# A change to a kernel

A Trainium2 kernel in raw Bass. Each change is traced through the code before it is run; then its result is given, and at the end why.

## The inputs

From the reference program:

~~~python
D_MODEL = 1024
BATCH = 1
SEQ = 512
DEPTH = 2
CHUNK = 64
Q_BLOCK = 128
HEAD_DIM = 64
A_HEADS = D_MODEL // HEAD_DIM
A_KV_HEADS = 4
IDX_HEADS = 8
IDX_DIM = 64
TOPK_MAX = 256
B_HEADS = D_MODEL // HEAD_DIM
D_FF = 4 * D_MODEL
ROPE_THETA = 10000.0
EPS = 1e-6
N_A = DEPTH // 2
N_B = DEPTH - N_A
A_Q = A_HEADS * HEAD_DIM
A_KV = A_KV_HEADS * HEAD_DIM
A_QI = IDX_HEADS * IDX_DIM
A_IN = A_Q + 2 * A_KV + A_QI + IDX_DIM + IDX_HEADS
A_SPLITS = [A_Q, A_Q + A_KV, A_Q + 2 * A_KV, A_Q + 2 * A_KV + A_QI, A_Q + 2 * A_KV + A_QI + IDX_DIM]
B_QK = B_HEADS * HEAD_DIM
B_KV_IN = 2 * B_QK + B_HEADS
N_MIXERS = 2
N_ATTN_LAYERS = (DEPTH + N_MIXERS - 1) // N_MIXERS
N_GMLP_LAYERS = DEPTH // N_MIXERS
N_HEADS = D_MODEL // HEAD_DIM
N_KV_HEADS = N_HEADS // 4
KV_GROUP = N_HEADS // N_KV_HEADS
Q_WIDTH = N_HEADS * HEAD_DIM
KV_WIDTH = N_KV_HEADS * HEAD_DIM
QKV_WIDTH = Q_WIDTH + 2 * KV_WIDTH
ROPE_PAIRS_AXIS = HEAD_DIM // 4
GRID_W = 64
GMLP_FFN = 6 * D_MODEL
N_MOD = 6
def setup_inputs(seed=0):
    out = dict(first_inputs(seed))
    for name, value in second_inputs(seed + 1).items():
        if name != "x":
            out[name + "_2"] = value
    return out
def setup_inputs(seed=0):
    import zlib
    import numpy as np
    out = dict(_drawn_inputs(seed))
    spreads = {}
    factors = {'g_attn_a': 3.299,
     'g_kv': 8.0,
     'g_attn_b': 8.0,
     'g_mlp': 4.682,
     'g_final': 5.289,
     'norm1_g_2': 2.997,
     'attn_q_norm_g_2': 8.0,
     'attn_k_norm_g_2': 8.0,
     'gmlp_b_in_2': 63.414,
     'gmlp_ln_g_2': 40.637,
     'gmlp_ln_b_2': 200.0,
     'gmlp_b_s_2': 43.427,
     'norm2_g_2': 8.0}
    for name, (base, spread) in spreads.items():
        noise = np.random.default_rng([zlib.crc32(name.encode()), seed]).standard_normal(out[name].shape)
        drawn = base * np.exp(spread * noise) if base else spread * noise
        out[name] = __import__('jax').numpy.asarray(drawn.astype(out[name].dtype))
    for name, factor in factors.items():
        out[name] = (out[name] * factor).astype(out[name].dtype)
    return out
~~~

## The kernel

This version passes the check below. Parts that the changes do not touch are left out, as marked.

~~~python
from contextlib import ExitStack
import numpy as np
import concourse.bass as bass
from concourse import mybir
ALU = mybir.AluOpType
ACT_F = mybir.ActivationFunctionType
F32 = mybir.dt.float32
F32R = mybir.dt.float32r
P = 128
S = 512
D = 1024
NT = S // P
KC = D // P
UC = 256
# ... lines 15 to 20 left out
class Gemm:
    def __init__(self, unit, tile, widths, by_token):
        self.unit, self.tile, self.widths, self.by_token = unit, tile, widths, by_token
        self.tiles_of = [NT if by_token else -(-k // P) for k in widths]
        self.tiles = sum(self.tiles_of)
        self.end = tile + self.tiles
def gemm_table():
    order = [("qi", 256, 0), ("ki", 72, 0), ("qj", 256, 0), ("qa", 1024, 0), ("ka", 256, 0), ("va", 256, 1), ("oa", D, 0)]
# ... lines 29 to 31 left out
    order += [("kc", 256, 0), ("qc", D, 0), ("vc", 256, 1), ("oc", D, 0)] + mlp(2) + [("gv", 3072, 1)]
# ... lines 33 to 43 left out
GEMM, UNIT_END = gemm_table()
# ... lines 45 to 49 left out
def fill_base(f):
    before = FILLS[:FILLS.index(f)]
    shared = sum(x in SHARED for x in before)
# ... lines 53 to 62 left out
class Until:
    def __init__(self, engine):
        self.engine, self.met = engine, {}
    def wait_ge(self, sem, value):
        if self.met.get(sem.name, 0) < value:
            self.met[sem.name] = value
            self.engine.wait_ge(sem, value)
# ... lines 70 to 72 left out
def body(nc, ctx, t, consts, out):
    def sem(name):
        return ctx.enter_context(nc.semaphore(name))
    def sb(name, shape, dt=F32, stack=ctx):
        return stack.enter_context(nc.sbuf_tensor(name, shape, dt))
    bank = [ctx.enter_context(nc.psum_tensor(f"bank{i}", [P, 512], F32)) for i in range(8)]
# ... lines 79 to 83 left out
    tmp = [sb(f"tmp{i}", [P, S]) for i in range(4)]
    held = [sb(f"held{i}", [P, S]) for i in range(3)]
    rstd = sb("rstd", [P, S])
    ident, ones, mean, eps = sb("ident", [P, P]), sb("ones", [P, P]), sb("mean", [P, 1]), sb("eps", [P, 1])
# ... lines 88 to 95 left out
    acc = [sb(f"acc{i}", [P, UC]) for i in range(2)]
# ... lines 97 to 99 left out
    R1, R2 = acc[0][0:114, 0:P], acc[1][0:96, 0:P]
    VEC, row, vec_rows = {}, 0, []
    for names, src in (
# ... lines 103 to 105 left out
    ):
        n = 24 if names == ("b_in",) else KC
        for k, name in enumerate(names):
            VEC[name] = V1[:, row + k * n:row + (k + 1) * n]
        rows = src.rearrange("(r k) -> r k", k=P) if len(names) == 1 else src.rearrange("l (r k) -> (l r) k", k=P)
        vec_rows.append((R1[row:row + n * len(names), :], rows))
        row += n * len(names)
    for name, src in (("qg", t["attn_q_norm_g_2"]), ("kg", t["attn_k_norm_g_2"])):
        for half in range(2):
            vec_rows.append((R1[row:row + 1, 64 * half:64 * half + 64], src))
# ... lines 116 to 118 left out
    vec_rows.append((bf[:], t["b_f"].partition_broadcast(P)))
    def mod(layer, k):
        return MOD[layer][:, 8 * k:8 * k + 8]
    with ExitStack() as region:
        XT, junk = sb("XT", [P, NT, D], F32, region), sb("junk", [P, D], F32, region)
    with ExitStack() as region:
        QA = sb("QA", [P, KC, S], F32, region)
        KA = [sb(f"KA{i}", [P, S], F32, region) for i in range(4)]
        VA = sb("VA", [P, NT, 256], F32, region)
        PA = [sb(f"PA{i}", [P, S], F32, region) for i in range(6)]
        TA = [sb(f"TA{i}", [P, S], F32, region) for i in range(6)]
        QI, KI, WI = sb("QI", [P, 4, S], F32, region), sb("KI", [P, S], F32, region), sb("WI", [P, NT, 8], F32, region)
        SC = [sb(f"SC{i}", [P, S], F32, region) for i in range(3)]
        SC2, top = sb("SCW", [P, S], F32, region), sb("top", [P, 8], F32, region)
        RL = [sb(f"RL{i}", [P, S], F32, region) for i in range(3)]
        M = [sb(f"MA{i}", [P, (i + 1) * P], F32, region) for i in range(NT)]
        rope_a = sb("rope_a", [P, 2, S], F32, region)
    Hhi, Hlo, gained = [], [], None
    with ExitStack() as region:
        Hhi = [sb(f"Hhi{i}", [P, KC, S], F32R, region) for i in range(2)]
        Hlo = [sb(f"Hlo{i}", [P, KC, S], F32R, region) for i in range(2)]
        gained = sb("gained", [P, S], F32, region)
    with ExitStack() as region:
        QB, KB, VB = sb("QB", [P, KC, S], F32, region), sb("KB", [P, KC, S], F32, region), sb("VB", [P, NT, D], F32, region)
        PBB = [sb(f"PBB{i}", [P, S], F32, region) for i in range(6)]
        TB = [sb(f"TB{i}", [P, S], F32, region) for i in range(6)]
        tsum, tri = sb("tsum", [P, S], F32, region), sb("tri", [P, S], F32, region)
        LF = sb("LF", [P, 4, NT * 16], F32, region)
        CK, CQ = sb("CK", [P, S], F32, region), sb("CQ", [P, S], F32, region)
        MH = [sb(f"MH{i}", [P, S], F32, region) for i in range(2)]
    with ExitStack() as region:
        QC = sb("QC", [P, KC, S], F32, region)
        KCC = [sb(f"KC{i}", [P, S], F32, region) for i in range(4)]
        VC = sb("VC", [P, NT, 256], F32, region)
        PC = [sb(f"PC{i}", [P, S], F32, region) for i in range(6)]
        TC = [sb(f"TC{i}", [P, S], F32, region) for i in range(6)]
# ... lines 155 to 166 stand in the diff
    tsum_in, rowa_in, bs_in, ln_in = (sem(n) for n in ("tsum_in", "rowa_in", "bs_in", "ln_in"))
    ws_in = [sem(f"ws_in{i}") for i in range(2)]
    out_done = sem("out_done")
    hi_done, lo_done, ada_step, ada_sum, mod_set, gain_set = (
        sem(n) for n in ("hi_done", "lo_done", "ada_step", "ada_sum", "mod_set", "gain_set"))
    tile_done, copied, h_set = sem("tile_done"), sem("copied"), sem("h_set")
    xq_done, x_hi, x_lo, x_lop = (sem(n) for n in ("xq_done", "x_hi", "x_lo", "x_lop"))
    sq_done, sq_add, ms_full, ms_root, ms_recip, rows_full, rows_kept = (
        sem(n) for n in ("sq_done", "sq_add", "ms_full", "ms_root", "ms_recip", "rows_full", "rows_kept"))
    set_done, xsq_done, vec_full, vec_set, silu_exp, silu_step = (
        sem(n) for n in ("set_done", "xsq_done", "vec_full", "vec_set", "silu_exp", "silu_step"))
    held_in, rot_full, rot_sin, rot_cos, rot_sum, rot_sump, key_copy, wi_full, wi_set = (
        sem(n) for n in ("held_in", "rot_full", "rot_sin", "rot_cos", "rot_sum", "rot_sump", "key_copy", "wi_full", "wi_set"))
    idx_full, idx_relu, idx_acc, sel_step = (sem(n) for n in ("idx_full", "idx_relu", "idx_acc", "sel_step"))
    sc_full, sc_out, ex_done, rc_done, pn_done, tr_full, tr_act, tr_dve, pv_done = (
        sem(n) for n in ("sc_full", "sc_out", "ex_done", "rc_done", "pn_done", "tr_full", "tr_act", "tr_dve", "pv_done"))
    c_set, f_in, lf_act, lf_dve, cs_full, cq_set, ck_set, mh_set = (
        sem(n) for n in ("c_set", "f_in", "lf_act", "lf_dve", "cs_full", "cq_set", "ck_set", "mh_set"))
# ... lines 185 to 194 stand in the diff
            ada_after[GEMM[f"m{m}u0"].unit + 1 + i] = 24 * m + i
    ring = []
    for u in range(len(UNIT_END)):
        ring.append(("w", u))
        if u in ada_after:
            ring.append(("ada", ada_after[u]))
    ring_at = {what: n for n, what in enumerate(ring)}
    def landed(what):
        n = ring_at[what]
        return raw[n % 2], raw_in[n % 2], 16 * (n // 2 + 1)
    def unit_source(u):
        name = max((g for g in GEMM if GEMM[g].unit <= u), key=lambda g: GEMM[g].unit)
        i = u - GEMM[name].unit
        k, at, r0 = GEMM[name].widths[i], UC * i, 0
        if name[0] == "m":
            m, g = int(name[1]), int(name[3])
            up, down = (t["w_up"], t["w_down"]) if m < 2 else (t["mlp_w_in_2"], t["mlp_w_out_2"])
            w = (up if name[2] == "u" else down)[m % 2]
            at, r0 = (at + g * D, 0) if name[2] == "u" else (at, g * D)
# ... lines 214 to 217 left out
        else:
            w, c0 = {
# ... lines 220 to 223 left out
                "oc": (t["attn_w_o_2"][0], 0), "gv": (t["gmlp_w_in_2"][0], 3072)}[name]
            at += c0
        return w[r0:r0 + D, at:at + k].rearrange("(c p) n -> p c n", p=P), k
    def freed_table():
        table, n = [], {"copied": 4, "h_set": 4, "held_in": 0, "up_q": 0, "f_in": 0, "gv_add": 0, "gu_in": 0}
        sems = {"copied": copied, "h_set": h_set, "held_in": held_in, "up_q": up_q, "f_in": f_in, "gv_add": gv_add, "gu_in": gu_in}
        table += [(h_set if c % 2 else copied, c // 2 + 1) for c in range(KC)]
        for name, gm in GEMM.items():
            by = {"q": "held_in", "k": "held_in", "v": "copied", "o": "h_set", "f": "f_in"}.get(name[0])
            if name in ("kb", "qb"):
                by = "copied"
            if name[0] == "m":
                by = "up_q" if name[2] == "u" else "h_set"
            if name[0] == "g":
                by = "gv_add" if name == "gv" else "gu_in" if name[1] == "u" else "h_set"
            if name == "oc":
                n["h_set"] += KC
            for _ in range(gm.tiles):
                n[by] += 1
                table.append((sems[by], n[by]))
        return table
    def unit_width(u):
        return next(g.widths[u - g.unit] for g in GEMM.values() if g.unit <= u < g.unit + len(g.widths))
    STEPS = [(c, i) for c in range(KC) for i in range(NT)]
    ATT = {"a": 0, "b": 1, "c": 2}
    PROBS, TURNED = {"a": PA, "b": PBB, "c": PC}, {"a": TA, "b": TB, "c": TC}
    def width(a, i):
# ... lines 251 to 256 stand in the diff
    def rot_adds(r):
        return (None, r - 4) if 5 <= r <= 12 else (r + 1 if r < 5 else r - 7, None)
    FREED = freed_table()
    def freed(g):
        return FREED[g]
    def tensor_program(pe):
        pe_until = Until(pe)
        def wait_unit_half(u, half):
            pe_until.wait_ge(lo_done, 2 * u + half + 1)
        def wait_chunk(f, c):
            dve, pool = low_parts(f, c)
            pe_until.wait_ge(x_lo, dve)
            if pool and f in SHARED:
                pe_until.wait_ge(x_lop, pool)
        def wait_bank(g):
            if g >= 4:
                pe_until.wait_ge(*freed(g - 4))
        def fm(name, source, chunk, after=None, first=False):
            hi, lo = source
            gm, o = GEMM[name], 0
            if first:
# ... lines 278 to 295 left out
            for i in range(int(first), len(gm.widths)):
                u = gm.unit + i
                s = u % 2
                for j in range(0, gm.widths[i], P):
                    rows = min(P, gm.widths[i] - j)
# ... lines 301 to 303 left out
                    for c in range(KC):
# ... lines 305 to 308 left out
                        pe.matmul(b[0:rows, :], whi[s][:, c, j:j + rows], hi[:, c, :], start=(c == 0), stop=False)
                        pe.matmul(b[0:rows, :], whi[s][:, c, j:j + rows], lo[:, c, :], start=False, stop=False)
                        m = pe.matmul(b[0:rows, :], wlo[s][:, c, j:j + rows], hi[:, c, :], start=False, stop=(c == KC - 1))
# ... lines 312 to 315 left out
        def tm(name, chunk, after=None):
            gm, o = GEMM[name], 0
            for i, k in enumerate(gm.widths):
# ... lines 319 to 337 left out
        def to_rows(b, col, done):
            for i in range(NT):
                m = pe.matmul(b[:, i * P:(i + 1) * P], col[:, i:i + 1].to_broadcast([P, P]), ident[:], start=True, stop=True)
            m.then_inc(done, 1)
        def mean_squares(e, gain=False):
            done, added = square_base(e)
            pe_until.wait_ge(sq_add, added + (KC - 2) * (1 + gain))
            for at, total in enumerate((rstd, gained)[:1 + gain]):
# ... lines 346 to 349 left out
            for at in range(1 + gain):
                last = held[(KC - 2) % 3] if not gain else held[(2 * (KC - 2) + at) % 3]
                for i in range(NT):
                    m = pe.matmul(bank[6][:, NT * at + i:NT * at + i + 1], last[:, i * P:(i + 1) * P], mean[:],
# ... lines 354 to 359 left out
        def rotation(r, p, rows=P):
# ... lines 361 to 368 left out
            pe.matmul(bank[4][0:rows, :], perm[p][0:rows, 0:rows], held[r % 3][0:rows, :], start=True, stop=True).then_inc(rot_full, 1)
        def attend(a, heads_q, heads_k, heads_v):
# ... lines 371 to 387 left out
            def turn(n):
                for e in range(2):
# ... lines 390 to 397 left out
                    for j in range(0, width(a, STEPS[n][1]), P):
                        m = pe.transpose(bank[4 + e][:, j:j + P], PROBS[a][r % 6][:, j:j + P], ident[:])
# ... lines 400 to 421 left out
        for c in range(KC):
            wait_bank(c)
            for i in range(NT):
                if c == 0:
                    pe_until.wait_ge(x_in[i], 16)
                m = pe.transpose(bank[c % 4][:, i * P:(i + 1) * P], XT[:, i, c * P:(c + 1) * P], ident[:])
# ... lines 428 to 432 left out
        pe.transpose(bank[4][:, 0:KC], R1[0:KC, :], ident[0:KC, 0:KC]).then_inc(vec_full, 1)
        def chunk_a(c):
            wait_chunk("a", c)
        fm("qi", X, chunk_a, first=True)
        pe_until.wait_ge(vec_set, 1)
        rotation(0, 0)
        def after_ki(o):
# ... lines 440 to 442 left out
            pe.transpose(bank[4][:, 0:114], R1, ident[0:114, 0:114]).then_inc(vec_full, 1)
            pe.transpose(bank[5][:, 0:96], R2, ident[0:96, 0:96]).then_inc(vec_full, 1)
        fm("ki", X, chunk_a, after_ki)
        def after_qj(o):
# ... lines 447 to 451 left out
            for i in range(NT):
                m = pe.transpose(bank[6][:, 8 * i:8 * i + 8], held[2][64:72, i * P:(i + 1) * P], ident[64:72, 64:72])
# ... lines 454 to 494 left out
        def mlp(m):
            def ada_sums(k):
                pe_until.wait_ge(ada_step, 8 * (k + 1))
                if k:
                    pe_until.wait_ge(mod_set, k)
                for j in range(2):
                    mm = pe.matmul(bank[7][:, j:j + 1], acc[k % 2][:, j * P:(j + 1) * P], ones[:, 0:1], start=True, stop=True)
# ... lines 502 to 506 left out
            for stage, (f, g) in enumerate(MLP_ORDER):
                name, done = f"m{m}{f}{g}", lambda o, stage=stage: after(stage, o)
                if f == "u":
                    fm(name, X, lambda c: wait_chunk(f"m{m}", c), done, first=(g == 0))
# ... lines 511 to 515 left out
        fm("kb", X, lambda c: wait_chunk("kv", c), first=True)
# ... lines 517 to 527 left out
        fm("qb", X, lambda c: wait_chunk("qb", c), first=True)
# ... lines 529 to 545 left out
        def head_means(n):
            pe_until.wait_ge(hn_sq, n + 1)
            pe_until.wait_ge(hn_root, n)
            pe.matmul(bank[6][:], head_mean[:], tmp[n % 2][:], start=True, stop=True).then_inc(hn_full, 1)
        fm("kc", X, lambda c: wait_chunk("c", c), first=True)
# ... lines 551 to 565 left out
        pe_until.wait_ge(rot_sum, 17)
        pe_until.wait_ge(key_copy, 8)
        for i in range(4):
            wait_bank(GEMM["vc"].end + i)
        attend("c",
               lambda h, i: QC[64 * (h % 2):64 * (h % 2) + 64, h // 2, i * P:(i + 1) * P],
               lambda h, w: KCC[h // 4][64 * (h % 2):64 * (h % 2) + 64, 0:w],
               lambda h, j: VC[:, j, 64 * (h // 4):64 * (h // 4) + 64])
        fm("oc", X, lambda c: wait_chunk("co", c))
        mean_squares("oc")
        norm_rows("oc")
        mlp(2)
        mean_squares("m2")
        norm_rows("m2")
        def after_gv(o):
            if o in (10, 18, 26, 34):
                k = (o - 10) // 8
                pe_until.wait_ge(ws_in[k % 2], 16 * (k // 2 + 1))
                if k >= 2:
                    pe_until.wait_ge(ws_set, k - 1)
# ... lines 586 to 620 stand in the diff
                for j in MIX_AFTER[f"gu{g}"].get(o, ()):
                    mix(j)
            def after_go(o, g=g):
                for j in MIX_AFTER[f"go{g}"].get(o, ()):
                    mix(j)
            fm(f"gu{g}", X, lambda c: wait_chunk("g", c), after_gu)
            fm(f"go{g}", (Yhi, Ylo), lambda c, g=g: pe_until.wait_ge(y_lo, 8 * g + c + 1), after_go, first=True)
        mean_squares("go")
        norm_rows("go")
        mlp(3)
        for i in range(NT):
            for half in range(2):
                n = 2 * i + half
                b = bank[(LAST_TILE + n) % 4]
                if n < 4:
                    wait_bank(LAST_TILE + n)
                elif n % 2:
                    pe_until.wait_ge(o_dve, n // 2 - 1)
                else:
                    pe_until.wait_ge(o_act, n // 2 - 1)
                for c in range(4):
                    g = GEMM["m3d3"].tile + 4 * half + c
                    pe_until.wait_ge(*freed(g))
                    m = pe.transpose(b[:, c * P:(c + 1) * P], HT[:, 4 * half + c, i * P:(i + 1) * P], ident[:])
                m.then_inc(o_full, 1)
    def scalar_program(act):
        act_until = Until(act)
        def split(u):
            src, arrived, value = landed(("w", u))
            k = unit_width(u)
            for half in range(2):
# ... lines 652 to 656 left out
                act.activation(whi[u % 2][:, c0:c1, 0:k], src[:, c0:c1, 0:k], ACT_F.Copy).then_inc(hi_done, 1)
        def units(name, evacuate, first=False):
            gm, o = GEMM[name], 0
            for i, n in enumerate(gm.tiles_of):
# ... lines 661 to 667 left out
        def fill(f, shift, old):
            for c in range(KC):
# ... lines 670 to 672 left out
                if shift is None:
                    act.activation(Xhi[:, c, :], tmp[c % 4][:], ACT_F.Copy).then_inc(x_hi, 1)
                else:
                    act.activation(Xhi[:, c, :], tmp[c % 4][:], ACT_F.Identity, bias=shift[:, c:c + 1]).then_inc(x_hi, 1)
        def square(e, g, c, gain=None):
# ... lines 678 to 682 left out
            for k, total in enumerate((rstd, gained)[:both]):
                n = both * (c - 1) + k
                q = total if c == 0 else held[n % 3]
# ... lines 686 to 692 left out
        def hold(name, r0, rows=P):
            def evacuate(o):
# ... lines 695 to 702 left out
                act.activation(held[r % 3][0:rows, :], bank[g % 4][0:rows, :], ACT_F.Copy).then_inc(held_in, 1)
# ... lines 704 to 730 left out
        def mlp(m, last=None):
            for stage, (f, g) in enumerate(MLP_ORDER):
                gm = GEMM[f"m{m}{f}{g}"]
                def up(o, gm=gm, g=g):
# ... lines 735 to 739 left out
                    act.activation(tmp[v % 2][:], bank[(gm.tile + o) % 4][:], ACT_F.Relu).then_inc(up_q, 1)
# ... lines 741 to 743 left out
                    act.activation(Hhi[g % 2][:, o, :], tmp[v % 2][:], ACT_F.Square).then_inc(h_hi, 1)
# ... lines 745 to 840 left out
        def head_squares(n):
# ... lines 842 to 844 left out
            act.activation(tmp[n % 2][:], held[(15 + n) % 3][:], ACT_F.Square).then_inc(hn_sq, 1)
            act_until.wait_ge(hn_full, n + 1)
            act.activation(tmp[n % 2][:], bank[6][:], ACT_F.Sqrt, bias=eps[:, 0:1]).then_inc(hn_root, 1)
# ... lines 848 to 871 left out
        def evac_gv(o):
            i, at = o % 4, UC * (o // 4)
            act_until.wait_ge(gv_add, o + 1)
            act.activation(VT[:, i, at:at + UC], VT[:, i, at:at + UC], ACT_F.Gelu).then_inc(gv_act, 1)
        units("gv", evac_gv)
        act_until.wait_ge(gv_stat, 28)
        act.activation(rsv[:], mv[:, :, 1], ACT_F.Sqrt, bias=eps[:, 0:1]).then_inc(gv_root, 1)
        act_until.wait_ge(gv_stat, 30)
        for f in range(6):
            z = VT[:, 3, 512 * f:512 * f + 512]
            act.activation(z, z, ACT_F.Identity, bias=nmr[:, 3:4], scale=rsv[:, 3:4]).then_inc(vn_act, 1)
        def mix_out(j):
            act_until.wait_ge(mix_q, j + 1)
            if j % 8 == 0 and j:
                act_until.wait_ge(tile_done, GEMM[f"go{j // 8 - 1}"].end)
            act.activation(Yhi[:, j % 8, :], held[j % 3][:], ACT_F.Copy).then_inc(y_hi, 1)
        for g in range(3):
            def evac_gu(o, g=g):
                j = 8 * g + o
                wait_tile(GEMM[f"gu{g}"].tile + o)
                if j >= 3:
                    act_until.wait_ge(y_lo, j - 2)
                act.activation(held[j % 3][:], bank[(GEMM[f"gu{g}"].tile + o) % 4][:], ACT_F.Gelu, bias=VEC["b_in"][:, j:j + 1]).then_inc(gu_in, 1)
# ... lines 895 to 902 left out
        for i in range(NT):
            act_until.wait_ge(o_full, 2 * i + 1)
            act.activation(O[:, i, 0:512], bank[(LAST_TILE + 2 * i) % 4][:], ACT_F.Copy).then_inc(o_act, 1)
    def vector_program(dve):
        dve_until = Until(dve)
# ... lines 908 to 914 left out
        def fill(f, gain, shift, rows, from_start=False):
            _, lo0, _ = fill_base(f)
            q0 = KC * NORMED.index(f)
            def low(c):
                q, hi, lo = tmp[c % 4][:], Xhi[:, c, :].bitcast(F32), Xlo[:, c, :]
# ... lines 920 to 924 left out
                else:
                    dve.scalar_tensor_tensor(lo, q, shift[:, c:c + 1], hi, ALU.add, ALU.subtract).then_inc(x_lo, 1)
            for c in range(KC):
# ... lines 928 to 936 left out
                dve.scalar_tensor_tensor(tmp[c % 4][:], HT[:, c, :], gain[:, c:c + 1], rows[:], ALU.mult, ALU.mult).then_inc(xq_done, 1)
# ... lines 938 to 940 left out
        def add_to_h(g, o, gate=None):
# ... lines 942 to 944 left out
            if gate is None:
                dve.tensor_tensor(HT[:, o, :], b[:], HT[:, o, :], ALU.add).then_inc(h_set, 1)
            else:
                dve.scalar_tensor_tensor(HT[:, o, :], b[:], gate[:, o:o + 1], HT[:, o, :], ALU.mult, ALU.add).then_inc(h_set, 1)
            h_written(o)
        def add_square(e, c, both=1):
            done, added = square_base(e)
            if 0 < c < KC - 1:
                for k, total in enumerate((rstd, gained)[:both]):
# ... lines 954 to 957 left out
                    dve.tensor_tensor(total[:], total[:], held[n % 3][:], ALU.add).then_inc(sq_add, 1)
# ... lines 959 to 964 left out
        def rotation_sin(r, rope, rows=P):
# ... lines 966 to 973 left out
            dve.tensor_tensor(tmp[2 + r % 2][0:rows, :], bank[4][0:rows, :], rope[0:rows, 1, :], ALU.mult).then_inc(rot_sin, 1)
        def rotation_sum(r, dst):
            dve_until.wait_ge(rot_cos, r + 1)
            dve_until.wait_ge(rot_sin, r + 1)
            dve.tensor_tensor(dst, held[r % 3][:], tmp[2 + r % 2][:], ALU.add).then_inc(rot_sum, 1)
        def rotation_keys(r, keys):
            dve_until.wait_ge(rot_cos, r + 1)
            dve_until.wait_ge(rot_sin, r + 1)
            for i in range(2):
                d = dve.tensor_tensor(keys[i][0:64, :], held[r % 3][64 * i:64 * i + 64, :], tmp[2 + r % 2][64 * i:64 * i + 64, :], ALU.add)
            d.then_inc(rot_sum, 1)
        def attend(a, mask, before=None):
            base, hi0 = 64 * ATT[a], fill_base(a + "o")[0]
            for n in range(len(STEPS) + 4):
                if n < len(STEPS):
# ... lines 989 to 992 left out
                    for r in (2 * n, 2 * n + 1):
# ... lines 994 to 999 left out
                        if mk is None:
                            dve.tensor_scalar(p[:, 0:w], b[:, 0:w], -0.125, None, ALU.mult, ALU.min, accum_out=st[:, 0:1]).then_inc(sc_out, 1)
                        else:
                            dve.tensor_tensor_reduce(p[:, 0:w], b[:, 0:w], mk, -0.125, 3e38, ALU.add, ALU.min, st[:, 0:1]).then_inc(sc_out, 1)
# ... lines 1004 to 1010 left out
                if 1 <= n < len(STEPS) + 1:
                    w = width(a, STEPS[n - 1][1])
                    for r in (2 * n - 2, 2 * n - 1):
# ... lines 1014 to 1017 left out
                        dve.tensor_scalar(p[:, 0:w], p[:, 0:w], st[:, 2:3], None, ALU.mult).then_inc(pn_done, 1)
# ... lines 1019 to 1022 left out
        def ada_block(k):
            src, arrived, value = landed(("ada", k))
            a, cd = acc[k % 2], cond[:, 2, :]
# ... lines 1026 to 1030 left out
            dve.tensor_scalar(a[:], src[:, 0, :], cd[:, 0:1], None, ALU.mult).then_inc(ada_step, 1)
            for c in range(1, KC):
                dve_until.wait_ge(ada_step, 8 * k + c)
                dve.scalar_tensor_tensor(a[:], src[:, c, :], cd[:, c:c + 1], a[:], ALU.mult, ALU.add).then_inc(ada_step, 1)
        def ada_out(k):
            layer, col = k // 24, 2 * (k % 24)
            dve_until.wait_ge(ada_sum, k + 1)
            dve.tensor_tensor(MOD[layer][:, col:col + 2], bank[7][:, 0:2], V2[:, 48 * layer + col:48 * layer + col + 2], ALU.add).then_inc(mod_set, 1)
        def mod_gains():
            dve_until.wait_ge(mod_set, 48)
            for layer in range(2):
                for k, norm in ((0, "n1"), (1, "n2")):
                    sc = MOD[layer][:, 8 + 24 * k:16 + 24 * k]
                    dve.scalar_tensor_tensor(GM[:, 2 * layer + k, :], sc, 1.0, VEC[f"{norm}_{layer}"], ALU.add, ALU.mult).then_inc(gain_set, 1)
            dve_until.wait_ge(gain_set, 1)
            dve.tensor_tensor(FG[:], GM[:, 0, :], VEC["g_final"], ALU.mult).then_inc(gain_set, 1)
        def mlp(m, gate=None):
            for stage, (f, g) in enumerate(MLP_ORDER):
# ... lines 1049 to 1051 left out
                for o in range(KC):
# ... lines 1053 to 1057 left out
                    if f == "u":
                        v = 32 * m + 8 * g + o
                        r = tmp[2 + v % 2]
# ... lines 1061 to 1063 left out
                        dve.tensor_tensor(r[:], tmp[v % 2][:], tmp[v % 2][:], ALU.mult).then_inc(up_r, 1)
# ... lines 1065 to 1073 left out
        dve.memset(ones[:], 1.0).then_inc(set_done, 1)
# ... lines 1075 to 1091 left out
        def select(pieces):
            for piece in pieces:
                i, k = piece // 25 + 1, piece % 25
                w, s = (i + 1) * P, SC[i - 1]
                if k < 8:
                    n = 8 * (i - 1) + k
                    dve_until.wait_ge(idx_relu, n + 1)
                    if k == 0:
                        dve_until.wait_ge(wi_set, 1)
                        dve.tensor_scalar(s[:, 0:w], RL[n % 3][:, 0:w], WI[:, i, 0:1], None, ALU.mult).then_inc(idx_acc, 1)
                    else:
                        dve_until.wait_ge(idx_acc, n)
                        dve.scalar_tensor_tensor(s[:, 0:w], RL[n % 3][:, 0:w], WI[:, i, k:k + 1], s[:, 0:w], ALU.mult, ALU.add).then_inc(idx_acc, 1)
# ... lines 1105 to 1115 left out
                else:
                    dve_until.wait_ge(sel_step, sel_n[0])
                    dve.tensor_scalar(M[i][:], s[:, 0:w], USED, -BIG, ALU.not_equal, ALU.mult).then_inc(sel_step, 1)
                    sel_n[0] += 1
                    mask_at[i] = sel_n[0]
        def rotation_a(n):
            if n == 2:
                dve_until.wait_ge(wi_full, 1)
                dve.tensor_scalar(WI[:], bank[6][:, 0:32].rearrange("p (i h) -> p i h", h=8), 8 ** -0.5 * 64 ** -0.5, None, ALU.mult).then_inc(wi_set, 1)
# ... lines 1125 to 1127 left out
                for half in range(2):
                    d = dve.tensor_tensor(KI[64 * half:64 * half + 64, :], held[2][0:64, :], tmp[2][0:64, :], ALU.add)
# ... lines 1130 to 1144 left out
        dve.tensor_scalar(cond[:, 0, :], cond[:, 0, :], 1.0, None, ALU.add).then_inc(silu_step, 1)
# ... lines 1146 to 1149 left out
        dve.tensor_tensor(cond[:, 2, :], cond[:, 1, :], VEC["c"], ALU.mult).then_inc(silu_step, 1)
# ... lines 1151 to 1179 left out
        for i in range(NT):
# ... lines 1181 to 1183 left out
            dve.tensor_tensor(LF[:, 0, 16 * i:16 * i + 16], bank[g % 4][:, 0:16], bf[:], ALU.add).then_inc(f_in, 1)
# ... lines 1185 to 1187 left out
        dve.tensor_scalar(LF[:, 2, :], LF[:, 3, :], 1.0, None, ALU.add).then_inc(lf_dve, 1)
# ... lines 1189 to 1194 left out
        for o in (0, 64):
            dve.tensor_scalar(CK[o:o + 16, :], bank[6][0:16, :], -8.0, None, ALU.mult).then_inc(ck_set, 1)
# ... lines 1197 to 1209 left out
        dve.tensor_tensor(r2[:, 0:NT], bank[6][:, NT:2 * NT], rcol[:, NT:2 * NT], ALU.mult).then_inc(fin_dve, 1)
        dve_until.wait_ge(fin_dve, 1)
        dve.tensor_tensor(r2[:, 0:NT], r2[:, 0:NT], rcol[:, NT:2 * NT], ALU.mult).then_inc(fin_dve, 1)
# ... lines 1213 to 1215 left out
        dve.tensor_tensor(r2[:, 0:NT], r2[:, NT:2 * NT], rcol[:, NT:2 * NT], ALU.mult).then_inc(fin_dve, 1)
# ... lines 1217 to 1219 left out
        def head_norm(n):
            dve_until.wait_ge(hn_root, n + 1)
            dve.reciprocal(tmp[n % 2][:], tmp[n % 2][:]).then_inc(hn_rec, 1)
            dve_until.wait_ge(hn_rec, n + 1)
            dve.scalar_tensor_tensor(held[(15 + n) % 3][:], held[(15 + n) % 3][:], VEC["kg" if n < 2 else "qg"], tmp[n % 2][:], ALU.mult, ALU.mult).then_inc(hn_out, 1)
# ... lines 1225 to 1232 left out
        for o in range(8):
# ... lines 1234 to 1237 left out
            dve.scalar_tensor_tensor(HT[:, o, :], HT[:, o, :], VEC["g_final"][:, o:o + 1], bank[5][:], ALU.mult, ALU.mult).then_inc(h_set, 1)
            h_written(o)
        head_norm(9)
        for n in range(7, 10):
            rotation_c(n)
        attend("c", lambda i, w: None)
        for o in range(KC):
            add_to_h(GEMM["oc"].tile + o, o, mod(0, 2))
            add_square("oc", o)
        recip("oc")
        wait_rows("oc")
        fill("m2", GM[:, 1, :], mod(0, 3), bank[6])
        mlp(2, mod(0, 5))
        recip("m2")
        wait_rows("m2")
        fill("g", GM[:, 2, :], mod(1, 0), bank[6])
        dve_until.wait_ge(rowa_in, 16)
        for o in range(GEMM["gv"].tiles):
            i, at, g = o % 4, UC * (o // 4), GEMM["gv"].tile + o
            if o in (11, 19, 27, 35):
# ... lines 1258 to 1271 stand in the diff
                f = at // 512
                dve_until.wait_ge(gv_act, o + 1)
                dve.bn_stats(bst[:, i, f, :], VT[:, i, 512 * f:512 * f + 512]).then_inc(gv_stat, 1)
        dve_until.wait_ge(gv_stat, 24)
        for i in range(NT):
            dve.bn_aggr(mv[:, i, :], bst[:, i, :, :]).then_inc(gv_stat, 1)
        dve_until.wait_ge(gv_root, 1)
        dve.reciprocal(rsv[:], rsv[:]).then_inc(gv_stat, 1)
        dve_until.wait_ge(gv_stat, 29)
        dve.scalar_tensor_tensor(nmr[:], mv[:, :, 0], -1.0, rsv[:], ALU.mult, ALU.mult).then_inc(gv_stat, 1)
        dve_until.wait_ge(gv_stat, 30)
        for f in range(6):
            for i in range(3):
# ... lines 1285 to 1303 stand in the diff
            dve_until.wait_ge(y_hi, j + 1)
            dve.tensor_tensor(Ylo[:, j % 8, :], q[:], Yhi[:, j % 8, :].bitcast(F32), ALU.subtract).then_inc(y_lo, 1)
        for g in range(3):
            for o in range(KC):
                j = 8 * g + o
                if g == 0:
                    mix(j)
                gate(j)
                if g and o < 6:
                    mix(j + 2)
            for o in range(KC):
                for j in MIX_AFTER[f"go{g}"].get(o - 1, ()):
                    mix(j)
                add_to_h(GEMM[f"go{g}"].tile + o, o, mod(1, 2))
                if g == 2:
                    add_square("go", o)
        recip("go")
        wait_rows("go")
        fill("m3", GM[:, 3, :], mod(1, 3), bank[6])
        mlp(3, mod(1, 5))
        for i in range(NT):
            dve_until.wait_ge(o_full, 2 * i + 2)
            dve.tensor_copy(O[:, i, 512:1024], bank[(LAST_TILE + 2 * i + 1) % 4][:]).then_inc(o_dve, 1)
    def gpsimd_program(pool):
        pool_until = Until(pool)
        def split(u):
            src, _, _ = landed(("w", u))
            k = unit_width(u)
            for half in range(2):
                c0, c1 = 4 * half, 4 * half + 4
                pool_until.wait_ge(hi_done, 2 * u + half + 1)
                pool.tensor_tensor(wlo[u % 2][:, c0:c1, 0:k], src[:, c0:c1, 0:k], whi[u % 2][:, c0:c1, 0:k].bitcast(F32), ALU.subtract).then_inc(lo_done, 1)
        def units(name, each=None):
            gm, o = GEMM[name], 0
            for i, n in enumerate(gm.tiles_of):
# ... lines 1339 to 1344 left out
        def fill(f):
            hi0 = fill_base(f)[0]
            for c in (1, 4, 7):
                pool_until.wait_ge(x_hi, hi0 + c + 1)
                pool.tensor_tensor(Xlo[:, c, :], tmp[c % 4][:], Xhi[:, c, :].bitcast(F32), ALU.subtract).then_inc(x_lop, 1)
        def rotation(r, rope, rows=P):
            pool_until.wait_ge(rot_full, r + 1)
            pool_until.wait_ge(rope_in, 16 if r < 15 else 32)
            pool.tensor_tensor(held[r % 3][0:rows, :], held[r % 3][0:rows, :], rope[0:rows, 0, :], ALU.mult).then_inc(rot_cos, 1)
            if 5 <= r <= 12:
                pool_until.wait_ge(rot_cos, r + 1)
                pool_until.wait_ge(rot_sin, r + 1)
                pool.tensor_tensor(QA[:, r - 5, :], held[r % 3][:], tmp[2 + r % 2][:], ALU.add).then_inc(rot_sump, 1)
# ... lines 1358 to 1392 left out
        for c in range(KC):
            if c >= 2:
                pool_until.wait_ge(sc_full, 64 + 8 * (c - 1))
            pool.tensor_scalar(MH[c % 2][:], CK[:], one_hot[:, c:c + 1], None, ALU.mult).then_inc(mh_set, 1)
# ... lines 1397 to 1406 left out
        units("gv")
# ... lines 1408 to 1411 left out
    def sync_program(sp):
        sp_until = Until(sp)
        def load(n):
            what = ring[n]
            if n >= 2:
                kind, k = ring[n - 2]
                if kind == "w":
                    sp_until.wait_ge(lo_done, 2 * k + 2)
                else:
                    sp_until.wait_ge(ada_step, 8 * k + 8)
            if what[0] == "w":
                src, k = unit_source(what[1])
            else:
                layer, col = what[1] // 24, UC * (what[1] % 24)
                src, k = t["ada_w_2"][layer][:, col:col + UC].rearrange("(c p) n -> p c n", p=P), UC
            sp.dma_start(raw[n % 2][:, :, 0:k], src).then_inc(raw_in[n % 2], 16)
        sp.dma_start(ident[:], consts["ident"]).then_inc(ident_in, 16)
        for i in range(NT):
            sp.dma_start(XT[:, i, :], t["x"][0, i * P:(i + 1) * P, :]).then_inc(x_in[i], 16)
        sp.dma_start(*vec_rows[0]).then_inc(gain_in, 16)
        load(0)
        load(1)
        for dst, src in vec_rows[1:]:
            sp.dma_start(dst, src).then_inc(vec_in, 16)
        for dst, name in ((head_mean, "head_mean"), (perm[0], "perm_half"), (perm[1], "perm_pair"), (one_hot, "one_hot")):
            sp.dma_start(dst[:], consts[name]).then_inc(const_in, 16)
        sp_until.wait_ge(tile_done, KC)
        sp.dma_start(rope_a[:], consts["rope_a"]).then_inc(rope_in, 16)
        gv = GEMM["gv"].unit
        for n in range(2, len(ring)):
            if ring[n] == ("w", GEMM["m0u1"].unit):
                sp_until.wait_ge(tile_done, GEMM["oa"].tile + 1)
                sp.dma_start(tri[:], consts["tri"]).then_inc(tsum_in, 16)
                sp.dma_start(tsum[:], consts["tsum"]).then_inc(tsum_in, 16)
            if ring[n] == ("w", GEMM["qc"].unit + 1):
                sp_until.wait_ge(tile_done, GEMM["m1d3"].end)
                sp.dma_start(rope_b[:], consts["rope_b"]).then_inc(rope_in, 16)
# ... lines 1449 to 1466 stand in the diff
            sp_until.wait_ge(o_dve, i + 1)
            sp.dma_start(out[0, i * P:(i + 1) * P, :], O[:, i, :]).then_inc(out_done, 16)
        sp_until.wait_ge(out_done, 16 * NT)
    tensor_program(nc.tensor)
    scalar_program(nc.scalar)
    vector_program(nc.vector)
    gpsimd_program(nc.gpsimd)
    sync_program(nc.sync)
def shape_constants():
    f = np.float32
    i = np.arange(P)
    inv = (1.0 / (f(10000.0) ** (np.arange(0, 64, 2, dtype=f) / f(64)))).astype(f)
    ang = np.arange(S, dtype=f)[:, None] * inv[None, :]
    c, s = np.cos(ang).T.astype(f), np.sin(ang).T.astype(f)
    rope_a = np.stack([np.tile(c, (4, 1)), np.concatenate([-s, s, -s, s])], 1)
    perm_half = np.zeros((P, P), f)
    perm_half[i, i ^ 32] = 1
    perm_pair = np.zeros((P, P), f)
    perm_pair[i, i ^ 1] = 1
    tok = np.arange(S)
    row = (tok // 64 - (S // 64) // 2).astype(f)
    col = (tok % 64 - 32).astype(f)
    freq = (f(10000.0) ** (-np.arange(16, dtype=f) / f(16))).astype(f)
    ang = np.concatenate([row[:, None] * freq, col[:, None] * freq], -1)
    c, s = np.cos(ang).T.astype(f), np.sin(ang).T.astype(f)
    sign = np.where(i % 2, 1.0, -1.0).astype(f)[:, None]
    rope_b = np.stack([c[(i % 64) // 2], sign * s[(i % 64) // 2]], 1)
    tri = np.zeros((P, S), f)
    tri[:, 384:] = np.where(i[None, :] > i[:, None], -BIG, 0.0)
    tsum = np.ones((P, S), f)
    tsum[:, 0:P] = i[:, None] <= i[None, :]
    heads = np.tile(np.eye(32, 16, dtype=f), (2, 1))
    one_hot = np.concatenate([heads[:, 0::2], heads[:, 1::2]], 0)
    return {
        "ident": np.eye(P, dtype=f), "head_mean": np.kron(np.eye(2), np.full((64, 64), 1 / 64)).astype(f),
        "perm_half": perm_half, "perm_pair": perm_pair, "one_hot": one_hot,
        "rope_a": rope_a.astype(f), "rope_b": rope_b.astype(f), "tri": tri, "tsum": tsum,
    }
def kernel(**inputs):
    import numpy as _np
# ... lines 1507 to 1513 stand in the diff
        arrays[f"in_{name}"] = a
        t[name] = nc.dram_tensor(f"in_{name}", a.shape, _mybir.dt.from_np(a.dtype), kind="ExternalInput").ap()
    for name, a in shape_constants().items():
        a = _np.ascontiguousarray(a)
        arrays[f"const_{name}"] = a
        consts[name] = nc.dram_tensor(f"const_{name}", a.shape, _mybir.dt.from_np(a.dtype), kind="ExternalInput").ap()
    out = nc.dram_tensor("out_0", (1, S, D), F32, kind="ExternalOutput").ap()
    program(nc, t, consts, out)
    r = _run(nc, [arrays], core_ids=[0])
    return r.results[0]["out_0"]
~~~

## The check

Each version is built for the chip and then run in the instruction-level simulator with its race detector on. The run must end, and the outputs must be finite and agree with the reference within bounds. A version can fail by a data race, a semaphore race, a deadlock, NaN or inf, wrong values, a read of memory that it has not written, or a refusal by the build. The simulator fills memory that was never written with NaN and refuses most reads of bytes that still belong to an earlier tile.

## Change 1, to the kernel above

~~~diff
--- before.py
+++ after.py
@@ -155,12 +155,12 @@
         rope_b = sb("rope_b", [P, 2, S], F32, region)
     with ExitStack() as region:
         VT, wsT, LNV = sb("VT", [P, NT, 3072], F32, region), sb("wsT", [P, 16, P], F32, region), sb("LNV", [P, 48], F32, region)
+        SIDE = sb("SIDE", [P, 24, P], F32, region)
         with ExitStack() as sub:
-            row_a = sb("row_a", [P, 3072], F32, sub)
+            row_a, BSB = sb("row_a", [P, 3072], F32, sub), sb("BSB", [P, 16 * P], F32, sub)
         Yhi, Ylo = sb("Yhi", [P, KC, S], F32R, region), sb("Ylo", [P, KC, S], F32R, region)
     with ExitStack() as region:
         O = sb("O", [P, NT, D], F32, region)
-    sums = acc[0][0:16, :]
     ident_in, gain_in, vec_in, const_in, rope_in = (sem(n) for n in ("ident_in", "gain_in", "vec_in", "const_in", "rope_in"))
     x_in = [sem(f"x_in{i}") for i in range(NT)]
     raw_in = [sem(f"raw_in{i}") for i in range(2)]
@@ -185,10 +185,10 @@
     up_q, h_hi, up_r, h_lo = (sem(n) for n in ("up_q", "h_hi", "up_r", "h_lo"))
     hn_sq, hn_full, hn_root, hn_rec, hn_out, fin_dve, fin_act, z_rows = (
         sem(n) for n in ("hn_sq", "hn_full", "hn_root", "hn_rec", "hn_out", "fin_dve", "fin_act", "z_rows"))
-    gv_add, gv_act, gv_stat, gv_root, vn_act, vn_dve, ws_full, ws_set, ln_full, sum_full, sum_set = (
-        sem(n) for n in ("gv_add", "gv_act", "gv_stat", "gv_root", "vn_act", "vn_dve", "ws_full", "ws_set", "ln_full", "sum_full", "sum_set"))
-    gu_in, mix_full, mix_side, mix_r, mix_q, y_hi, y_lo, o_act, o_dve, o_full = (
-        sem(n) for n in ("gu_in", "mix_full", "mix_side", "mix_r", "mix_q", "y_hi", "y_lo", "o_act", "o_dve", "o_full"))
+    gv_add, gv_act, gv_stat, gv_root, vn_act, vn_dve, ws_full, ws_set, ln_full, sum_full, side_set = (
+        sem(n) for n in ("gv_add", "gv_act", "gv_stat", "gv_root", "vn_act", "vn_dve", "ws_full", "ws_set", "ln_full", "sum_full", "side_set"))
+    gu_in, mix_full, mix_r, mix_q, y_hi, y_lo, o_act, o_dve, o_full = (
+        sem(n) for n in ("gu_in", "mix_full", "mix_r", "mix_q", "y_hi", "y_lo", "o_act", "o_dve", "o_full"))
     ada_after = {}
     for m in range(2):
         for i in range(24):
@@ -251,6 +251,10 @@
         return S if a == "c" else (i + 1) * P
     def turned_by(a, r):
         return 48 * ATT[a] + r - r // 4, 16 * ATT[a] + r // 4 + 1
+    def mix_parts(j):
+        first, last = (P * j) // 192, (P * j + P - 1) // 192
+        return [(0, P, first)] if first == last else [(0, 64, first), (64, 64, last)]
+    SIDES = sum(len(mix_parts(j)) for j in range(24))
     MIX_AFTER = {"gu0": {1: (0, 1), 2: (2,), 3: (3,), 4: (4,), 5: (5,), 6: (6, 7)}, "go0": {3: (8,), 5: (9,)}, "go1": {3: (16,), 5: (17,)}, "go2": {}}
     for g in (1, 2):
         MIX_AFTER[f"gu{g}"] = {o: (8 * g + o + 2,) for o in range(6)}
@@ -586,35 +590,26 @@
                 for g in range(4):
                     m = pe.transpose(bank[4 + k % 2][:, g * P:(g + 1) * P], tmp[k % 2][:, g * P:(g + 1) * P], ident[:])
                 m.then_inc(ws_full, 1)
-            if o == 44:
+            if o == 36:
                 pe_until.wait_ge(ln_in, 32)
                 pe_until.wait_ge(ws_set, 3)
                 pe.transpose(bank[4][:, 0:48], tmp[2][0:48, 0:P], ident[0:48, 0:48]).then_inc(ln_full, 1)
-                pe_until.wait_ge(ws_set, 4)
-                for g in range(16):
-                    m = pe.matmul(bank[5][:, g:g + 1], wsT[:, g, :], ones[:, 0:1], start=True, stop=True)
-                m.then_inc(sum_full, 1)
-            if o == 45:
-                pe_until.wait_ge(sum_set, 1)
-                pe.transpose(bank[5][0:16, 0:P], tmp[3][:, 0:16], ident[:]).then_inc(sum_full, 1)
+            if o == 38:
+                pe_until.wait_ge(ws_set, 5)
+                for k in range(4):
+                    pe.matmul(bank[4 + k][:], ones[:], wsT[:, 4 * k:4 * k + 4, :].rearrange("p g q -> p (g q)"), start=True, stop=True).then_inc(sum_full, 1)
         tm("gv", lambda c: wait_chunk("g", c), after_gv)
         def mix(j):
-            b, b2 = bank[4 + j % 2], bank[6 + j % 2]
-            if j == 0:
-                pe_until.wait_ge(sum_set, 2)
-                pe_until.wait_ge(ws_set, 5)
-                pe_until.wait_ge(bs_in, 16)
-            if j >= 2:
-                pe_until.wait_ge(mix_r, j - 1)
+            b, parts = bank[4 + j % 4], mix_parts(j)
+            if j < 4:
+                pe_until.wait_ge(side_set, SIDES)
+            else:
+                pe_until.wait_ge(mix_r, j - 3)
             pe_until.wait_ge(vn_act, j // 4 + 1)
             pe_until.wait_ge(vn_dve, 3 * (j // 4) + 3)
-            first, last = (P * j) // 192, (P * j + P - 1) // 192
-            parts = [(0, P, first)] if first == last else [(0, 64, first), (64, 64, last)]
             for i in range(NT):
                 for o, rows, g in parts:
-                    pe.matmul(b[o:o + rows, i * P:(i + 1) * P], VT[:, i, P * j + o:P * j + o + rows], wsT[:, g, :], start=True, stop=True)
-            for o, rows, g in parts:
-                m = pe.matmul(b2[o:o + rows, 0:2 * P], ident[0:16, g:g + 1].to_broadcast([16, rows]), sums, start=True, stop=True)
+                    m = pe.matmul(b[o:o + rows, i * P:(i + 1) * P], VT[:, i, P * j + o:P * j + o + rows], wsT[:, g, :], start=True, stop=True)
             m.then_inc(mix_full, 1)
         for g in range(3):
             def after_gu(o, g=g):
@@ -1258,14 +1253,18 @@
                 k = (o - 11) // 8
                 dve_until.wait_ge(ws_full, k + 1)
                 dve.tensor_copy(wsT[:, 4 * k:4 * k + 4, :].rearrange("p g q -> p (g q)"), bank[4 + k % 2][:]).then_inc(ws_set, 1)
-            if o == 45:
+            if o == 37:
                 dve_until.wait_ge(ln_full, 1)
                 dve.tensor_copy(LNV[:], bank[4][:, 0:48]).then_inc(ws_set, 1)
-                dve_until.wait_ge(sum_full, 1)
-                dve.tensor_copy(tmp[3][:, 0:16], bank[5][:, 0:16]).then_inc(sum_set, 1)
-            if o == 46:
-                dve_until.wait_ge(sum_full, 2)
-                dve.tensor_copy(sums[:, 0:P], bank[5][0:16, 0:P]).then_inc(sum_set, 1)
+            if 39 <= o < 47:
+                for j in range(3 * (o - 39), 3 * (o - 39) + 3):
+                    for p0, rows, gr in mix_parts(j):
+                        dve_until.wait_ge(ws_set, 5)
+                        dve_until.wait_ge(bs_in, 16)
+                        dve_until.wait_ge(sum_full, gr // 4 + 1)
+                        dve.scalar_tensor_tensor(
+                            SIDE[p0:p0 + rows, j, :], bank[4 + gr // 4][p0:p0 + rows, P * (gr % 4):P * (gr % 4) + P], LNV[p0:p0 + rows, 24 + j:25 + j],
+                            BSB[p0:p0 + rows, P * gr:P * gr + P], ALU.mult, ALU.add).then_inc(side_set, 1)
             wait_tile(g)
             dve.tensor_tensor(VT[:, i, at:at + UC], bank[g % 4][:, 0:UC], row_a[:, at:at + UC], ALU.add).then_inc(gv_add, 1)
             if at % 512:
@@ -1285,19 +1284,16 @@
                 z = VT[:, i, 512 * f:512 * f + 512]
                 dve.tensor_scalar(z, z, rsv[:, i:i + 1], nmr[:, i:i + 1], ALU.mult, ALU.add).then_inc(vn_dve, 1)
         def mix(j):
-            b, b2, r, side = bank[4 + j % 2], bank[6 + j % 2], tmp[j % 2], tmp[2 + j % 2]
-            if j >= 2:
-                dve_until.wait_ge(mix_q, j - 1)
+            b, r = bank[4 + j % 4], tmp[j % 4]
+            if j >= 4:
+                dve_until.wait_ge(mix_q, j - 3)
+            dve_until.wait_ge(side_set, SIDES)
             dve_until.wait_ge(mix_full, j + 1)
-            dve.tensor_copy(side[:, 0:P], b2[:, P:2 * P]).then_inc(mix_side, 1)
-            dve_until.wait_ge(mix_side, 2 * j + 1)
-            dve.scalar_tensor_tensor(side[:, 0:P], b2[:, 0:P], LNV[:, 24 + j:25 + j], side[:, 0:P], ALU.mult, ALU.add).then_inc(mix_side, 1)
-            dve_until.wait_ge(mix_side, 2 * j + 2)
             dve.scalar_tensor_tensor(
                 r[:].rearrange("p (i q) -> p i q", q=P), b[:].rearrange("p (i q) -> p i q", q=P), LNV[:, j:j + 1],
-                side[:, 0:P].unsqueeze(1).to_broadcast([P, NT, P]), ALU.mult, ALU.add).then_inc(mix_r, 1)
+                SIDE[:, j, :].unsqueeze(1).to_broadcast([P, NT, P]), ALU.mult, ALU.add).then_inc(mix_r, 1)
         def gate(j):
-            r, q = tmp[j % 2], held[j % 3]
+            r, q = tmp[j % 4], held[j % 3]
             dve_until.wait_ge(mix_r, j + 1)
             dve_until.wait_ge(gu_in, j + 1)
             dve.tensor_tensor(q[:], r[:], q[:], ALU.mult).then_inc(mix_q, 1)
@@ -1449,18 +1445,17 @@
             if ring[n] == ("w", gv + 1):
                 sp_until.wait_ge(tile_done, GEMM["m2d3"].end)
                 sp.dma_start(row_a[:], t["gmlp_b_in_2"][0, 3072:6144].partition_broadcast(P)).then_inc(rowa_in, 16)
-                sp_until.wait_ge(mod_set, 48)
-                sp.dma_start(sums[:, P:2 * P], t["gmlp_b_s_2"][0]).then_inc(bs_in, 16)
+                sp.dma_start(BSB[:], t["gmlp_b_s_2"][0].rearrange("g p -> (g p)").partition_broadcast(P)).then_inc(bs_in, 16)
             for k in range(4):
                 if ring[n] == ("w", gv + 3 + 2 * k):
                     sp_until.wait_ge(x_lo, low_parts("g", KC - 1)[0])
                     if k >= 2:
                         sp_until.wait_ge(ws_full, k - 1)
+                    if k == 1:
+                        for n, src in enumerate((t["gmlp_ln_g_2"][0], t["gmlp_ln_b_2"][0])):
+                            sp.dma_start(tmp[2][24 * n:24 * n + 24, 0:P], src.rearrange("(r k) -> r k", k=P)).then_inc(ln_in, 16)
                     sp.dma_start(tmp[k % 2][:].rearrange("p (g q) -> p g q", q=P),
                                  t["gmlp_w_s_2"][0, 4 * k:4 * k + 4].rearrange("g p q -> p g q")).then_inc(ws_in[k % 2], 16)
-            if ring[n] == ("w", gv + 11):
-                for k, src in enumerate((t["gmlp_ln_g_2"][0], t["gmlp_ln_b_2"][0])):
-                    sp.dma_start(tmp[2][24 * k:24 * k + 24, 0:P], src.rearrange("(r k) -> r k", k=P)).then_inc(ln_in, 16)
             load(n)
         for i in range(NT):
             sp_until.wait_ge(o_act, i + 1)
@@ -1507,7 +1502,7 @@
     import concourse.bacc as _bacc
     from concourse import mybir as _mybir
     from concourse.bass_utils import run_bass_kernel_spmd as _run
-    nc = _bacc.Bacc("TRN2", target_bir_lowering=False, num_devices=1)
+    nc = _bacc.Bacc("TRN2", target_bir_lowering=False, num_devices=1, dynamic_dma_scratch_size=2048)
     arrays, t, consts = {}, {}, {}
     for name in inputs:
         a = _np.ascontiguousarray(inputs[name])
~~~

### Trace

1. The diff in order:
- Memory: `SIDE` [P, 24, P] joins the gMLP region, `BSB` [P, 2048] joins `row_a` in `sub`, and the `sums` alias of `acc[0]` goes.
- Semaphores: `sum_set` and `mix_side` go, `side_set` comes.
- Helpers: `mix_parts` and `SIDES`.
- PE `after_gv`: the LN transpose moves from o == 44 to 36, and at o == 38 four ones-matmuls write banks 4..7. PE `mix` rotates banks 4..7.
- DVE: LNV copy at o == 37, SIDE built at o = 39..46, `mix`/`gate` rotate `tmp[0..3]`.
- Sync: BSB load, with the `mod_set` wait removed. The LN loads move inside the k == 1 branch.
- Build call: `dynamic_dma_scratch_size=2048`.

2. Space. SIDE takes 24*128*4 = 12288 B per partition. `sub` grows from 12288 to 12288 + 8192 = 20480 B, while Yhi and Ylo after it take 2*8*512*4 = 32768 B, so the region's peak grows by SIDE only. The scratch argument falls to 2048; the Trainium skill gives the DMA-descriptor scratch as 16 KiB per partition, so 14336 B come back. 12288 < 14336, and no printed DMA is issued from GpSimd. The full total cannot be formed, but the net does not grow.

3. `mix_parts`: j=0 covers 0..127, group 0. j=1 covers 128..255, groups 0 and 1, giving parts (0,64,0),(64,64,1). j=2 covers 256..383, group 1. j=23 covers 2944..3071, group 15. That is 4 parts per three j, so SIDES = 32. DVE runs 8 visits (o = 39..46) of three j, 24 in all, so `side_set` reaches 32.

4. ws and LN on banks 4 and 5. `ws_set` counts 1..4 at o = 11, 19, 27, 35 and 5 at o = 37. PE at 36 waits `ws_set` 3, which is k=2 leaving bank 4, then transposes into bank 4. PE at 38 waits 5, so banks 4 and 5 are drained before the four matmuls. Bank 6 was read by `fill("g", ..., bank[6])`, earlier on the DVE queue and awaited through X chunks and the later `ws_set`. Each matmul has 512 fp32 columns, one bank. These waits close it.

5. SIDE operands: `bank[4 + gr // 4][p0:...]` is the only PSUM input, `BSB[p0:...]` the only SBUF tensor, and the `LNV` scalar starts on the same partition as BSB. VectorE may take one PSUM input. ones.T @ wsT gives every partition the sum over the contracted index, so SIDE = sum * ln_b + b_s. BSB is awaited by `bs_in` 16, LNV by `ws_set` 5. It closes.

6. Could `mix` meet stale banks or tmp? PE for j < 4 waits `side_set` 32, so all SIDE reads of banks 4..7 are over. For j >= 4 it waits `mix_r` j-3, e.g. j=4 waits 1, the read of bank 4 by j=0. DVE for j=4 waits `mix_q` 1, the gate of j=0 that read `tmp[0]`. j=23 waits 20, which is j=19 on the same slot. Yhi may overlie BSB, but its first write follows `mix_q` 1, after all SIDE work. It closes.

7. BSB load: it follows `tile_done` at m2d3's end, as row_a's does. The dropped `mod_set` wait guarded `acc[0]`, which this DMA no longer writes.

8. LN loads. The outer loop is `for n in range(2, len(ring)):` and the moved code reads
`if k == 1: for n, src in enumerate((...)): sp.dma_start(tmp[2][24 * n:24 * n + 24, 0:P], ...)`.
The old loop used `k` as its counter, at the end of the body. Does the new `n` survive to `load(n)`? Nothing between reassigns it. After the two trips n = 1. The DMA to `tmp[k % 2]` still uses k = 1 and is correct. For k = 2 and 3 the test uses ring[1], which is ("w", 1), and is false. Then `load(n)` is `load(1)`. Python restores n only at the next outer trip.

9. What `load(1)` does at that visit: `if n >= 2` is false, so no wait on `lo_done` is issued. `sp.dma_start(raw[1][:, :, 0:k], src).then_inc(raw_in[1], 16)` writes the weights of unit 1 again into `raw[1]`. The proper load of ("w", gv + 5) is never issued.

10. Who still uses `raw[1]`? All 48 ada entries stand before gv, so units from gv on are consecutive in the ring. Let N be the true index of gv + 5. If N is odd, the earlier user of raw[1] is N-2, unit gv + 3. If N is even, it is N-1, unit gv + 4, issued one visit earlier. The exact parity rests on `order` lines left out.

11. Odd N: the last `lo_done` wait on SP came with load N-1, for unit gv + 2: 2*(gv + 2) + 2. The split of gv + 3, by ScalarE (`act.activation(whi..., src[...])`) and then Pool (`wlo = src - whi`), needs 2*(gv + 3) + 2, which SP has not awaited. The other SP waits at this visit are `x_lo` for fill g only; `ws_full` is for k >= 2. So the stray DMA write is unordered with those reads, and with the earlier DMA's own write, since SP never waits on `raw_in`. The Trainium skill says two DMAs on one queue are not ordered.

12. Even N: load N-1 for gv + 4 went into raw[1] immediately before, and neither its landing nor its split is awaited. It is the same race, tighter. In that case raw_in[0] would also lack 16 for gv + 5 and the split of a later unit would stop. The overwrite comes before that stop in either parity.

13. Secondary effects. The stray increment shares raw_in[1] with an in-flight load, so the wait for gv + 3 or gv + 4 could be met by either DMA's increments; that is a semaphore hazard of the same origin. With odd N the counts come out right afterwards, but gv + 5 is multiplied with unit 1's weights, giving wrong gv columns at 1280..1535. Both follow from the same line.

14. Weighing: the memory and bank changes in steps 2 to 7 close. The shadowed `n` gives, on every schedule, an unguarded DMA write to `raw[1]` against reads and a write that nothing orders. It is met first, while gv is being loaded, ahead of any wrong output or stall. A semaphore race on `raw_in[1]` is the nearest rival, then a hang or wrong values. The forecast is a data race.

Verdict before the run: it fails with a data race (chance of passing: 3 in 100).

### Result

The version failed with a data race.

~~~text
RaceCondition: Single-core race (core 0)
WRITE(raw1) without proper synchronization with prior op WRITE(raw1) that updates raw_in1 to 1504, but this WRITE only waited on raw_in1 >= 1488. Both are SDMA packets (numbered per (queue, engine) ring, over the whole run, in the order their producers registered them): prior is packets on HWDGE queue of SP (qSPDynamicHW) engines 0,1,2,3,4,5,6,7,8,9,10,11,12,13,14,15 (#218 on engine 0); current is packets on HWDGE queue of SP (qSPDynamicHW) engines 0,1,2,3,4,5,6,7,8,9,10,11,12,13,14,15 (#223 on engine 0): same ring (engine 0), but no packet from #218 up to (not including) #223 carries DMB or W [cut]
Prior Instruction I-24002 :  SP DMACopy wait:S[lo_done]>=276 out=[dt.float32@raw1_set:[[2048, 128], [256, 8], [1, 256]]] in=[dt.float32@in_gmlp_w_in_2_set+3840:[[6144, 128], [786432, 8], [1, 256]]] queue=qSPDynamicHW mode=Copy oob_is_err=True cce_op=AluOpType.bypass single_packet=False ant_dge_precooked=True  update:S[raw_in1]+=16
Current Instruction I-24008 :  SP DMACopy out=[dt.float32@raw1_set:[[2048, 128], [256, 8], [1, 72]]] in=[dt.float32@in_w_in_a_set+2048:[[2120, 128], [271360, 8], [1, 72]]] queue=qSPDynamicHW mode=Copy oob_is_err=True cce_op=AluOpType.bypass single_packet=False ant_dge_precooked=True  update:S[raw_in1]+=16
~~~

## Trying a fix

Steps 8, 9 and 11 found this. The message fits odd N: prior I-24002 loads columns from 3840, unit gv + 3, after `lo_done` 276, so gv is 136; I-24008 is unit 1, 72 wide from column 2048. The inner loop needs its own name; the cut packet clause changes nothing.

~~~diff
--- before.py
+++ after.py
@@ -1453,6 +1453,6 @@
                         sp_until.wait_ge(ws_full, k - 1)
                     if k == 1:
-                        for n, src in enumerate((t["gmlp_ln_g_2"][0], t["gmlp_ln_b_2"][0])):
-                            sp.dma_start(tmp[2][24 * n:24 * n + 24, 0:P], src.rearrange("(r k) -> r k", k=P)).then_inc(ln_in, 16)
+                        for part, src in enumerate((t["gmlp_ln_g_2"][0], t["gmlp_ln_b_2"][0])):
+                            sp.dma_start(tmp[2][24 * part:24 * part + 24, 0:P], src.rearrange("(r k) -> r k", k=P)).then_inc(ln_in, 16)
                     sp.dma_start(tmp[k % 2][:].rearrange("p (g q) -> p g q", q=P),
                                  t["gmlp_w_s_2"][0, 4 * k:4 * k + 4].rearrange("g p q -> p g q")).then_inc(ws_in[k % 2], 16)
~~~

With `part`, `n` still names gv + 5 at `load(n)`, so the wait on `lo_done` for unit gv + 3 returns and `ring[n]` is right for k = 2 and 3. Counts and space stay as they are. The early load into `tmp[2]` follows the `x_lo` wait, and PE reads it at o == 36. A fault hidden in the SIDE or bank rotation would show now; steps 4 to 6 find none, so the risk is small. Chance of passing: 90 in 100.

The patched version passed the check.

The pass confirms that the shadowed `n` was the fault, and the check found no second one behind it; the patched version was not run on a chip. The patch cures it: `load(n)` again issues gv + 5 with its `lo_done` wait. Nothing of the change is given up, neither the early LN loads nor the SIDE table. Another name for the outer index would also do, at more lines.

## Why change 1 failed

The rule rests on the Trainium skill's DMA page: two DMAs on one queue are not ordered, so when the later one writes the bytes that the earlier one writes, as here, it has to be ordered after the earlier one's completion, for example by a wait on its semaphore or, as with `lo_done` here, by a wait on work that itself waited on it. Before the change the LN loop overwrote `k`, after its last use, so `load(n)` kept its index and its wait. A chip's values would be wrong (not run): the failing code never loads gv + 5, whatever the timing.

The trace in hindsight. Steps 8, 9 and 11 decided it: the shadowed index, the skipped wait and the unordered earlier DMA. The result settles the parity that step 10 left to unprinted lines: N is odd.
Step 13 is false in "gv + 5 is multiplied with unit 1's weights": unit 1 is 72 wide, so only columns 1280..1351 would get them; 1352..1535 would keep gv + 3's weights (not run).
Step 12, the even case that did not occur, is imprecise in "the split of a later unit would stop": the split of gv + 5 itself would be the first to stop, since the next load into `raw[0]` waits on that split's `lo_done`. Its closing "in either parity" is false: with odd N the counts come out right, as step 13 says, and there is no such stop.
The patched version has none of step 13's effects. Step 2 left the full space total unformed; the patched version shows that the build accepts it.

To carry over. When a Python loop inside another loop is added, moved or given a new variable, check that its variable is not an outer name still used below it, here the `n` that `load(n)` uses to choose the unit, the buffer and whether to wait.
